# Ordering of the rotary-table loads, the last token-group load and the first key copy against the weight ring whose memory they reuse

A Trainium2 kernel in raw Bass, reviewed for correctness before it was run.

## The reference

~~~python
import jax, jax.numpy as jnp
from jax import lax
import numpy as np
D_MODEL = 1024
BATCH = 1
SEQ = 256
DEPTH = 1
DEC_BATCH = 1
DEC_SEQ = 1024
PAST_LEN = 512
GRID_W = 64
HEAD_DIM = 64
ATTN_SCALE = HEAD_DIM ** -0.5
EPS = 1e-6
NA_HEADS = 8
NA_WIDTH = NA_HEADS * HEAD_DIM
NA_KH = 8
NA_KW = 16
NA_QCB = 16
NA_KCB = 32
NA_NCB = GRID_W // NA_QCB
WA_Q_HEADS = 8
WA_KV_HEADS = 2
WA_GROUP = WA_Q_HEADS // WA_KV_HEADS
WA_WIDTH = WA_Q_HEADS * HEAD_DIM
WA_KV_WIDTH = WA_KV_HEADS * HEAD_DIM
WINDOW = 128
WA_BLOCK = 128
ROPE_HALF = HEAD_DIM // 2
ROPE_BASE = 10000.0
IN_SPLITS = (NA_WIDTH, NA_WIDTH, NA_WIDTH, NA_WIDTH,
             WA_WIDTH, WA_KV_WIDTH, WA_KV_WIDTH, WA_WIDTH,
             D_MODEL, D_MODEL)
D_IN = 4 * NA_WIDTH + 2 * WA_WIDTH + 2 * WA_KV_WIDTH + 2 * D_MODEL
kernel_name = "hybrid_natten_swa_diffusion_step"
def _rmsnorm(x):
    xf = x.astype(jnp.float32)
    return (xf * lax.rsqrt(jnp.mean(xf * xf, axis=-1, keepdims=True) + EPS)).astype(x.dtype)
def _modulation(cvec, w_ada, b_ada):
    m = jax.nn.silu(cvec) @ w_ada + b_ada
    return m[..., :D_MODEL], m[..., D_MODEL:2 * D_MODEL], m[..., 2 * D_MODEL:]
def _project(x, shift, scale, w_in):
    h = _rmsnorm(x) * (1.0 + scale) + shift
    p = h @ w_in
    outs, off = [], 0
    for w in IN_SPLITS:
        outs.append(p[..., off:off + w])
        off += w
    return outs
def _merge(x, oa, za, ob, zb, ga, gb, gate, w_br_a, w_br_b, w_out):
    ya = (oa * jax.nn.silu(za)) @ w_br_a
    yb = (ob * jax.nn.silu(zb)) @ w_br_b
    h = jax.nn.sigmoid(ga) * ya + jax.nn.sigmoid(gb) * yb
    return x + gate * (h @ w_out)
def _softmax_f32(s):
    return jax.nn.softmax(s.astype(jnp.float32), axis=-1)
def _axial_rope(x):
    T = x.shape[1]
    t = jnp.arange(T)
    row = (t // GRID_W).astype(jnp.float32)
    col = (t % GRID_W).astype(jnp.float32)
    inv = ROPE_BASE ** (-jnp.arange(0, ROPE_HALF, 2, dtype=jnp.float32) / ROPE_HALF)
    n = ROPE_HALF // 2
    def rot(xh, pos):
        ang = pos[:, None] * inv[None, :]
        cos = jnp.cos(ang)[:, None, :].astype(x.dtype)
        sin = jnp.sin(ang)[:, None, :].astype(x.dtype)
        x1, x2 = xh[..., :n], xh[..., n:]
        return jnp.concatenate([x1 * cos - x2 * sin, x1 * sin + x2 * cos], axis=-1)
    return jnp.concatenate([rot(x[..., :ROPE_HALF], row), rot(x[..., ROPE_HALF:], col)], axis=-1)
def _dense_attn(q, k, v):
    s = jnp.einsum('bqhd,bkhd->bhqk', q, k).astype(jnp.float32) * ATTN_SCALE
    p = _softmax_f32(s).astype(v.dtype)
    o = jnp.einsum('bhqk,bkhd->bqhd', p, v)
    return o.reshape(q.shape[0], q.shape[1], -1)
def _dense_sink_gqa(q, k, v, sink):
    s = jnp.einsum('bqkgd,bskd->bkgqs', q, k).astype(jnp.float32) * ATTN_SCALE
    sink_col = jnp.broadcast_to(sink.reshape(WA_KV_HEADS, WA_GROUP)[None, :, :, None, None].astype(jnp.float32),
                                s.shape[:-1] + (1,))
    p = _softmax_f32(jnp.concatenate([s, sink_col], axis=-1))[..., :-1].astype(v.dtype)
    o = jnp.einsum('bkgqs,bskd->bqkgd', p, v)
    return o.reshape(q.shape[0], q.shape[1], -1)
def _neighbourhood_attn(q, k, v, ck, cv, rpb):
    B, T, H, Dh = q.shape
    rows = T // GRID_W
    kh = min(NA_KH, rows)
    r = jnp.arange(rows)
    row_start = jnp.clip(r - kh // 2, 0, rows - kh)
    row_idx = row_start[:, None] + jnp.arange(kh)
    j = jnp.arange(NA_NCB)
    kcol_start = jnp.clip(j * NA_QCB - (NA_KCB - NA_QCB) // 2, 0, GRID_W - NA_KCB)
    kcol_idx = kcol_start[:, None] + jnp.arange(NA_KCB)
    qcol = j[:, None] * NA_QCB + jnp.arange(NA_QCB)
    win_start = jnp.clip(qcol - NA_KW // 2, 0, GRID_W - NA_KW)
    kc = kcol_idx[:, None, :]
    col_ok = (kc >= win_start[..., None]) & (kc < win_start[..., None] + NA_KW)
    dr = row_idx - r[:, None]
    dc = jnp.clip(kc - qcol[..., None], -(NA_KW - 1), NA_KW - 1)
    bias = rpb[:, dr[:, None, None, :, None] + NA_KH - 1, dc[None, :, :, None, :] + NA_KW - 1]
    bias = bias.astype(jnp.float32)
    bias = jnp.where(col_ok[None, None, :, :, None, :], bias, -jnp.inf)
    bias = bias.transpose(1, 2, 0, 3, 4, 5).reshape(rows, NA_NCB, H, NA_QCB, kh * NA_KCB)
    qg = q.reshape(B, rows, NA_NCB, NA_QCB, H, Dh)
    kgrid = k.reshape(B, rows, GRID_W, H, Dh)
    vgrid = v.reshape(B, rows, GRID_W, H, Dh)
    ri = row_idx[:, None, :, None]
    ci = kcol_idx[None, :, None, :]
    kb = kgrid[:, ri, ci].reshape(B, rows, NA_NCB, kh * NA_KCB, H, Dh)
    vb = vgrid[:, ri, ci].reshape(B, rows, NA_NCB, kh * NA_KCB, H, Dh)
    s_nb = jnp.einsum('brjqhd,brjkhd->brjhqk', qg, kb).astype(jnp.float32) * ATTN_SCALE + bias[None]
    s_ctx = jnp.einsum('brjqhd,bshd->brjhqs', qg, ck).astype(jnp.float32) * ATTN_SCALE
    p = _softmax_f32(jnp.concatenate([s_nb, s_ctx], axis=-1)).astype(v.dtype)
    nk = kh * NA_KCB
    o = (jnp.einsum('brjhqk,brjkhd->brjqhd', p[..., :nk], vb)
         + jnp.einsum('brjhqs,bshd->brjqhd', p[..., nk:], cv))
    return o.reshape(B, T, H * Dh)
def _window_sink_gqa(q, k, v, ck, cv, sink):
    B, T = q.shape[0], q.shape[1]
    nb = T // WA_BLOCK
    P = ck.shape[1]
    qb = q.reshape(B, nb, WA_BLOCK, WA_KV_HEADS, WA_GROUP, HEAD_DIM)
    pad = ((0, 0), (WA_BLOCK, WA_BLOCK), (0, 0), (0, 0))
    kp = jnp.pad(k, pad).reshape(B, nb + 2, WA_BLOCK, WA_KV_HEADS, HEAD_DIM)
    vp = jnp.pad(v, pad).reshape(B, nb + 2, WA_BLOCK, WA_KV_HEADS, HEAD_DIM)
    kband = jnp.concatenate([kp[:, :-2], kp[:, 1:-1], kp[:, 2:]], axis=2)
    vband = jnp.concatenate([vp[:, :-2], vp[:, 1:-1], vp[:, 2:]], axis=2)
    blk = jnp.arange(nb)
    qpos = blk[:, None] * WA_BLOCK + jnp.arange(WA_BLOCK)
    kpos = blk[:, None] * WA_BLOCK - WA_BLOCK + jnp.arange(3 * WA_BLOCK)
    ok = ((jnp.abs(kpos[:, None, :] - qpos[:, :, None]) <= WINDOW)
          & (kpos >= 0)[:, None, :] & (kpos < T)[:, None, :])
    s_nb = jnp.einsum('bnqkgd,bnskd->bnkgqs', qb, kband).astype(jnp.float32) * ATTN_SCALE
    s_nb = jnp.where(ok[None, :, None, None], s_nb, -jnp.inf)
    s_ctx = jnp.einsum('bnqkgd,bskd->bnkgqs', qb, ck).astype(jnp.float32) * ATTN_SCALE
    sink_col = jnp.broadcast_to(sink.reshape(WA_KV_HEADS, WA_GROUP)[None, None, :, :, None, None].astype(jnp.float32),
                                s_nb.shape[:-1] + (1,))
    p = _softmax_f32(jnp.concatenate([s_nb, s_ctx, sink_col], axis=-1)).astype(v.dtype)
    nk = 3 * WA_BLOCK
    o = (jnp.einsum('bnkgqs,bnskd->bnqkgd', p[..., :nk], vband)
         + jnp.einsum('bnkgqs,bskd->bnqkgd', p[..., nk:nk + P], cv))
    return o.reshape(B, T, WA_WIDTH)
def _context_layer(x, c_ctx, w_ada, b_ada, w_in, sink, w_br_a, w_br_b, w_out):
    B, S, _ = x.shape
    shift, scale, gate = _modulation(c_ctx, w_ada, b_ada)
    qa, ka, va, za, qb, kb, vb, zb, ga, gb = _project(x, shift, scale, w_in)
    qa = qa.reshape(B, S, NA_HEADS, HEAD_DIM)
    ka = ka.reshape(B, S, NA_HEADS, HEAD_DIM)
    va = va.reshape(B, S, NA_HEADS, HEAD_DIM)
    qb = qb.reshape(B, S, WA_KV_HEADS, WA_GROUP, HEAD_DIM)
    kb = kb.reshape(B, S, WA_KV_HEADS, HEAD_DIM)
    vb = vb.reshape(B, S, WA_KV_HEADS, HEAD_DIM)
    oa = _dense_attn(qa, ka, va)
    ob = _dense_sink_gqa(qb, kb, vb, sink)
    y = _merge(x, oa, za, ob, zb, ga, gb, gate, w_br_a, w_br_b, w_out)
    return y, ka, va, kb, vb
def _latent_layer(x, c, ck_a, cv_a, ck_b, cv_b, w_ada, b_ada, w_in, rpb, sink, w_br_a, w_br_b, w_out):
    B, T, _ = x.shape
    shift, scale, gate = _modulation(c, w_ada, b_ada)
    qa, ka, va, za, qb, kb, vb, zb, ga, gb = _project(x, shift[:, None], scale[:, None], w_in)
    qa = qa.reshape(B, T, NA_HEADS, HEAD_DIM)
    ka = ka.reshape(B, T, NA_HEADS, HEAD_DIM)
    va = va.reshape(B, T, NA_HEADS, HEAD_DIM)
    qb = _axial_rope(qb.reshape(B, T, WA_Q_HEADS, HEAD_DIM)).reshape(B, T, WA_KV_HEADS, WA_GROUP, HEAD_DIM)
    kb = _axial_rope(kb.reshape(B, T, WA_KV_HEADS, HEAD_DIM))
    vb = vb.reshape(B, T, WA_KV_HEADS, HEAD_DIM)
    oa = _neighbourhood_attn(qa, ka, va, ck_a, cv_a, rpb)
    ob = _window_sink_gqa(qb, kb, vb, ck_b, cv_b, sink)
    return _merge(x, oa, za, ob, zb, ga, gb, gate[:, None], w_br_a, w_br_b, w_out)
def setup_inputs(seed: int = 0) -> dict:
    key = jax.random.key(seed)
    ks = jax.random.split(key, 20)
    f32 = jnp.float32
    nrm = lambda k, shp, s: jax.random.normal(k, shp, f32) * s
    return {
        "x_prompt": nrm(ks[0], (BATCH, SEQ, D_MODEL), 1.0),
        "x_sample": nrm(ks[1], (DEC_BATCH, DEC_SEQ, D_MODEL), 1.0),
        "cache_a_k": nrm(ks[2], (DEC_BATCH, DEPTH, PAST_LEN, NA_HEADS, HEAD_DIM), 1.0),
        "cache_a_v": nrm(ks[3], (DEC_BATCH, DEPTH, PAST_LEN, NA_HEADS, HEAD_DIM), 1.0),
        "cache_b_k": nrm(ks[4], (DEC_BATCH, DEPTH, PAST_LEN, WA_KV_HEADS, HEAD_DIM), 1.0),
        "cache_b_v": nrm(ks[5], (DEC_BATCH, DEPTH, PAST_LEN, WA_KV_HEADS, HEAD_DIM), 1.0),
        "c": nrm(ks[6], (DEC_BATCH, D_MODEL), 1.0),
        "c_ctx": nrm(ks[7], (D_MODEL,), 1.0),
        "w_ada": nrm(ks[8], (DEPTH, D_MODEL, 3 * D_MODEL), D_MODEL ** -0.5),
        "b_ada": nrm(ks[9], (DEPTH, 3 * D_MODEL), 0.02),
        "w_in": nrm(ks[10], (DEPTH, D_MODEL, D_IN), D_MODEL ** -0.5),
        "rpb_a": nrm(ks[11], (DEPTH, NA_HEADS, 2 * NA_KH - 1, 2 * NA_KW - 1), 0.1),
        "sink_b": nrm(ks[12], (DEPTH, WA_Q_HEADS), 0.5),
        "w_br_a": nrm(ks[13], (DEPTH, NA_WIDTH, D_MODEL), NA_WIDTH ** -0.5),
        "w_br_b": nrm(ks[14], (DEPTH, WA_WIDTH, D_MODEL), WA_WIDTH ** -0.5),
        "w_out": nrm(ks[15], (DEPTH, D_MODEL, D_MODEL), D_MODEL ** -0.5),
        "final_norm_g": 1.0 + nrm(ks[16], (D_MODEL,), 0.02),
    }
def reference(x_prompt, x_sample, cache_a_k, cache_a_v, cache_b_k, cache_b_v, c, c_ctx,
              w_ada, b_ada, w_in, rpb_a, sink_b, w_br_a, w_br_b, w_out, final_norm_g):
    xp, xs = x_prompt, x_sample
    new_ak, new_av, new_bk, new_bv = [], [], [], []
    for l in range(DEPTH):
        xp, ka, va, kb, vb = _context_layer(xp, c_ctx, w_ada[l], b_ada[l], w_in[l], sink_b[l],
                                            w_br_a[l], w_br_b[l], w_out[l])
        new_ak.append(ka)
        new_av.append(va)
        new_bk.append(kb)
        new_bv.append(vb)
        xs = _latent_layer(xs, c, cache_a_k[:, l], cache_a_v[:, l], cache_b_k[:, l], cache_b_v[:, l],
                           w_ada[l], b_ada[l], w_in[l], rpb_a[l], sink_b[l], w_br_a[l], w_br_b[l], w_out[l])
    y_prompt = _rmsnorm(xp) * final_norm_g
    y_sample = _rmsnorm(xs) * final_norm_g
    new_a_k = jnp.stack(new_ak, axis=1)
    new_a_v = jnp.stack(new_av, axis=1)
    new_b_k = jnp.stack(new_bk, axis=1)
    new_b_v = jnp.stack(new_bv, axis=1)
    return (y_prompt, y_sample, new_a_k, new_a_v, new_b_k, new_b_v)
_drawn_inputs = setup_inputs
def setup_inputs(seed=0):
    import zlib
    import numpy as np
    out = dict(_drawn_inputs(seed))
    spreads = {}
    factors = {'cache_a_k': 3.364,
     'cache_a_v': 3.015,
     'cache_b_k': 3.808,
     'cache_b_v': 3.406,
     'rpb_a': 64.0,
     'sink_b': 28.856,
     'final_norm_g': 8.197}
    for name, (base, spread) in spreads.items():
        noise = np.random.default_rng([zlib.crc32(name.encode()), seed]).standard_normal(out[name].shape)
        drawn = base * np.exp(spread * noise) if base else spread * noise
        out[name] = __import__('jax').numpy.asarray(drawn.astype(out[name].dtype))
    for name, factor in factors.items():
        out[name] = (out[name] * factor).astype(out[name].dtype)
    return out
~~~

## The kernel before

This version failed with a data race:

~~~text
RaceCondition: Single-core race (core 0)
WRITE(cos) without proper synchronization with prior op WRITE(wada) that updates ring_in5 to 48, but this WRITE only waited on ring_in5 >= 32. Both are SDMA packets (numbered per (queue, engine) ring, over the whole run, in the order their producers registered them): prior is packets on HWDGE queue of SP (qSPDynamicHW) engines 0,1,2,3,4,5,6,7,8,9,10,11,12,13,14,15 (#26 on engine 0); current is packets on HWDGE queue of SP (qSPDynamicHW) engines 0,1,2,3,4,5,6,7,8,9,10,11,12,13,14,15 (#28 on engine 0): same ring (engine 0), but no packet from #26 up to (not including) #28 carries DMB or WB, and  [cut]
Prior Instruction I-92 :  SP DMACopy wait:S[ada_used]>=10 out=[dt.float32@wada_set+5120:[[6144, 128], [320, 3], [1, 320]]] in=[dt.float32@in_w_v_set+2240:[[5120, 128], [640, 3], [1, 320]]] queue=qSPDynamicHW mode=Copy oob_is_err=True cce_op=AluOpType.bypass single_packet=False ant_dge_precooked=True  update:S[ring_in5]+=16
Current Instruction I-96 :  SP DMACopy wait:S[ada_used]>=16 out=[dt.float32@cos_set:[[1024, 128], [1, 1024]]] in=[dt.float32@in_cos_set:[[1024, 128], [1, 1024]]] queue=qSPDynamicHW mode=Copy oob_is_err=True cce_op=AluOpType.bypass single_packet=False ant_dge_precooked=True  update:S[table_in]+=16
~~~

Parts that the change does not touch are left out, as marked.

~~~python
from contextlib import ExitStack
import numpy as np
import concourse.bass as bass
from concourse import mybir
F32 = mybir.dt.float32
F32R = mybir.dt.float32r
ALU = mybir.AluOpType
ACT = mybir.ActivationFunctionType
AX = mybir.AxisListType
P = 128
D = 1024
KD = D // P
LAT, PROMPT = 1024, 256
TOK = LAT + PROMPT
PAST = 512
HD = 64
GRID_W = 64
ROWS = LAT // GRID_W
NA_HEADS, NA_KH, NA_KW = 8, 8, 16
QR, QC = 8, 16
KR, KC = 12, 32
NCB = GRID_W // QC
KC0 = [min(max(j * QC - (KC - QC) // 2, 0), GRID_W - KC) for j in range(NCB)]
BIAS_TYPE = [0, 1, 1, 2]
TYPE_BLOCK = [0, 1, 3]
TYPE_OFF = [KC0[j] - j * QC for j in TYPE_BLOCK]
BR, BC = 16, 48
WINDOW = 128
NB = KR * KC
SW = PAST + NB
PAIRS = 4
EPS = 1e-6
QSCALE = -(HD ** -0.5)
BIG = 1e30
VH = 10
UNIT = 320
UNITS = TOK // UNIT
GROUPS = [(0, 512), (512, 512), (1024, 256)]
GATE_BLOCKS = 24
GPP = 3
STEPS = 10
CHUNKS = [1, 1] + [4] * 8
CHUNK0 = [sum(CHUNKS[:s]) for s in range(STEPS)]
NCHUNK = sum(CHUNKS)
def split_mm(eng, out, lhs, rhs, n_k):
    for k in range(n_k):
        for i, (a, b) in enumerate(((0, 0), (0, 1), (1, 0))):
            mm = eng.matmul(out, lhs(a, k), rhs(b, k), start=(k == 0 and i == 0), stop=(k == n_k - 1 and i == 2))
    return mm
def front(nc, io, block, left, right, right_later, ident, scol, hm, wv, wkb, wt, wraw, craw, w_in, w_hi, w_lo):
    def sem(name):
        return nc.alloc_semaphore(name=name)
    ccol, bcol, modf, ss, rms, rstd, epsc = left["ccol"], left["bcol"], left["modf"], left["ss"], left["rms"], left["rstd"], left["epsc"]
    x1, x2, h32, pick = left["x1"], left["x2"], left["h32"], left["pick"]
    wada, x0 = right["wada"], right["x0"]
    cos, sin, raw, swp, rot = (right_later[n] for n in ("cos", "sin", "raw", "swp", "rot"))
    kst, vst, vout, kout, gw = (right_later[n] for n in ("kst", "vst", "vout", "kout", "gw"))
    mod_ps, t_ps, k_ps, v_ps = (right_later[n] for n in ("mod_ps", "t_ps", "k_ps", "v_ps"))
    junk = left["junk"]
    modrow = h32[0:2, :, :]
    gacc = x1[:, 2:4, :]
    grow = sin[0:2, :]
    XG = [(0, 4), (4, 4), (8, 2)]
    CHUNK = [(g, k) for g in range(3) for k in range(KD)]
    TT = TOK // P
    HW = VH * HD // 2
    VK = [(0, 3), (3, 3), (6, 2)]
    UNITS_V = [(t, 0) for t in range(4)] + [(t, 1) for t in range(4)] + [(t, n) for t in range(4, TT) for n in range(2)]
    TILE_AT = [13, 15, 18]
    TILE_SLOT = [2, 0, 1]
    GATE_AT = 9
    RING = 8
    SHIFT, KEYS, VALUES0, SCALE, VALUES1 = 0, 8, 9, 12, 20
    small_in, ident_in, eps_set, pick_set, table_in = (
        sem(n) for n in ("small_in", "ident_in", "eps_set", "pick_set", "table_in"))
    x_in = [sem(f"x_in{g}") for g in range(3)]
    ring_in = [sem(f"ring_in{i}") for i in range(RING)]
    silu_done, ada_used, mod_row, mod_col, mod_ready = (
        sem(n) for n in ("silu_done", "ada_used", "mod_row", "mod_col", "mod_ready"))
    sq_done, rms_done, rstd_done, xn_done, xt_done = (
        sem(n) for n in ("sq_done", "rms_done", "rstd_done", "xn_done", "xt_done"))
    h_done, hi_done, lo_done, wv_hi, wv_lo, wk_hi, wk_lo = (
        sem(n) for n in ("h_done", "hi_done", "lo_done", "wv_hi", "wv_lo", "wk_hi", "wk_lo"))
    k_mm, k_raw, k_swp, k_cos, k_sin, k_rot, k_hi, k_lo, k_copy, k_out = (
        sem(n) for n in ("k_mm", "k_raw", "k_swp", "k_cos", "k_sin", "k_rot", "k_hi", "k_lo", "k_copy", "k_out"))
    mm_done, v_hi, v_lo, v_copy, vo_out = (sem(n) for n in ("v_mm", "v_hi", "v_lo", "v_copy", "vo_out"))
    v_out = [sem(f"v_out{i}") for i in range(4)]
    wg_in = [sem(f"wg_in{i}") for i in range(2)]
    gb_in, g_acc, g_mm, g_row, g_out = (sem(n) for n in ("gb_in", "g_acc", "g_mm", "g_row", "g_out"))
    def x(g):
        return (x0, x1, x2)[g]
    def ring(n):
        s = n % RING
        return wada[:, s, :] if s < 6 else x2[:, s - 6, :]
    def ring_wait(eng, n):
        eng.wait_ge(ring_in[n % RING], 16 * (n // RING + 1))
    def values_raw(n):
        k0, nk = VK[n % 3]
        return ring(VALUES0 + n if n < 3 else VALUES1 + n - 3)[:, 0:nk * HW].rearrange("p (k c) -> p k c", c=HW)
    def values_split(n, part):
        k0, nk = VK[n % 3]
        return wv[:, part, k0:k0 + nk, (n // 3) * HW:(n // 3 + 1) * HW]
    def wgate(kg):
        return (gw, craw)[kg % 2]
    def tokens(g):
        return XG[g][0] * P, XG[g][1] * P
    @block.sync
    def _(sp):
        def load_x(g):
            t0, n = XG[g]
            sp.dma_start(x(g)[:, :, :], io["x"][t0 * P:(t0 + n) * P, :].rearrange("(t p) d -> p t d", p=P)
                         ).then_inc(x_in[g], 16)
        def load_ada(half, k):
            n = (SHIFT, SCALE)[half] + k
            if n >= SCALE and n - RING < KEYS:
                sp.wait_ge(ada_used, n - RING + 1)
            elif n >= SCALE and n - RING == KEYS:
                sp.wait_ge(wk_lo, 1)
            elif n >= SCALE:
                sp.wait_ge(wv_lo, n - RING - VALUES0 + 1)
            sp.dma_start(ring(n), io["w_ada"][k * P:(k + 1) * P, half * D:(half + 1) * D]).then_inc(ring_in[n % RING], 16)
        def load_keys():
            sp.wait_ge(ada_used, KEYS - RING + 1)
            sp.dma_start(ring(KEYS), io["w_kb"]).then_inc(ring_in[KEYS % RING], 16)
        def load_v(m):
            n = VALUES0 + m if m < 3 else VALUES1 + m - 3
            used = n - RING if n < SCALE else KD + n - RING - SCALE
            sp.wait_ge(ada_used, used + 1)
            k0, nk = VK[m % 3]
            sp.dma_start(values_raw(m), io["w_v"][:, k0:k0 + nk, (m // 3) * HW:(m // 3 + 1) * HW]
                         ).then_inc(ring_in[n % RING], 16)
        def load_gate(kg):
            if kg >= 2:
                sp.wait_ge(g_acc, 2 * (kg - 1))
            sp.dma_start(wgate(kg)[:, :], io["w_ada"][kg * P:(kg + 1) * P, 2 * D:3 * D]).then_inc(wg_in[kg % 2], 16)
        def load_tile(n):
            src = (io["w_gate"][0], io["w_q"][0], io["w_ka"][0])[n]
            if n > 0:
                sp.wait_ge(w_lo, n)
            sp.dma_start(wraw[:, :], src).then_inc(w_in, 16)
        def store_v(u):
            t, n = UNITS_V[u]
            if t >= 8:
                e = t - 8
                sp.wait_ge(v_copy, 2 * e + n + 1)
                if n == 0:
                    sp.dma_start(io["new_av"][e * P:(e + 1) * P, 0:HW], vout[:, e, 0:HW]).then_inc(vo_out, 16)
                else:
                    sp.dma_start(io["new_av"][e * P:(e + 1) * P, HW:], vout[:, e, HW:8 * HD]).then_inc(vo_out, 16)
                    sp.dma_start(io["new_bv"][e * P:(e + 1) * P, :], vout[:, e, 8 * HD:]).then_inc(vo_out, 16)
            sp.wait_ge(v_lo, u + 1)
            sp.dma_start(io["v_d"][t * P:(t + 1) * P, n * 2 * HW:(n + 1) * 2 * HW],
                         vst[:, u % 4, :, :].rearrange("p h c -> p (h c)").bitcast(F32)).then_inc(v_out[u % 4], 16)
        sp.dma_start(ccol[:, :, :], io["c_col"]).then_inc(small_in, 16)
        sp.dma_start(bcol[:, :], io["b_col"]).then_inc(small_in, 16)
        for k in range(4):
            load_ada(0, k)
        sp.dma_start(ident[:, :], io["ident"]).then_inc(ident_in, 16)
        load_x(0)
        for k in range(4, KD):
            load_ada(0, k)
        load_keys()
        for m in range(3):
            load_v(m)
        for k in range(KD):
            load_ada(1, k)
        load_x(1)
        for m in range(3, 6):
            load_v(m)
        sp.wait_ge(ada_used, 2 * KD)
        sp.dma_start(cos[:, :], io["cos"]).then_inc(table_in, 16)
        sp.dma_start(sin[:, :], io["sin"]).then_inc(table_in, 16)
        sp.wait_ge(wv_lo, 6)
        load_x(2)
        sp.wait_ge(xn_done, XG[1][0])
        load_gate(0)
        load_gate(1)
        for u in range(GATE_AT + 2):
            store_v(u)
        sp.wait_ge(k_sin, 2)
        sp.dma_start(grow, io["b_gate"].to_broadcast([2, D])).then_inc(gb_in, 16)
        load_gate(2)
        sp.wait_ge(lo_done, len(CHUNK))
        load_tile(0)
        load_gate(3)
        store_v(11)
        load_gate(4)
        store_v(12)
        load_gate(5)
        store_v(13)
        load_tile(1)
        load_gate(6)
        store_v(14)
        load_gate(7)
        store_v(15)
        load_tile(2)
        for u in range(16, 2 * TT):
            store_v(u)
            if u == 17:
                sp.wait_ge(k_copy, 1)
                sp.dma_start(io["new_bk"], kout[:, :]).then_inc(k_out, 16)
                sp.wait_ge(k_lo, 3)
                for part in range(2):
                    for kv in range(2):
                        sp.dma_start(io["kb_d"][kv, part], kst[kv * HD:(kv + 1) * HD, part, :].bitcast(F32)
                                     ).then_inc(k_out, 16)
        sp.wait_ge(g_row, 1)
        sp.dma_start(io["gate_d"], grow).then_inc(g_out, 16)
        for i in range(4):
            sp.wait_ge(v_out[i], 16 * 2 * TT // 4)
        sp.wait_ge(vo_out, 96)
        sp.wait_ge(k_out, 80)
        sp.wait_ge(g_out, 16)
    @block.gpsimd
    def _(pool):
        pool.memset(epsc[:, :], EPS).then_inc(eps_set, 1)
        pool.memset(pick[:, :], 0.0).then_inc(pick_set, 1)
        pool.wait_ge(pick_set, 1)
        pool.memset(pick[:, 0:1], 1.0).then_inc(pick_set, 1)
        pool.memset(pick[:, 3:4], 1.0).then_inc(pick_set, 1)
    @block.tensor
    def _(pe):
        def modulation(half, k):
            ring_wait(pe, (SHIFT, SCALE)[half] + k)
            for c in range(2):
                mm = pe.matmul(v_ps[0:2, 2 * half + c, :], scol[:, k, :],
                               ring((SHIFT, SCALE)[half] + k)[:, c * 512:(c + 1) * 512],
                               start=(k == 0), stop=(k == KD - 1))
            mm.then_inc(ada_used, 1)
        def columns(half):
            for b in range(KD):
                if b % 4 == 0:
                    pe.wait_ge(mod_row, 2 * half + b // 4 + 1)
                blk = half * KD + b
                mm = pe.transpose(mod_ps[:, 2 * blk:2 * blk + 2], modrow[:, b // 4, (b % 4) * P:(b % 4 + 1) * P],
                                  ident[0:2, 0:2])
            mm.then_inc(mod_col, 1)
        def transposed(i):
            g, k = CHUNK[i]
            pe.wait_ge(xn_done, XG[g][0] + XG[g][1])
            if i >= 2:
                pe.wait_ge(h_done, i - 1)
            for t in range(XG[g][1]):
                mm = pe.transpose(t_ps[:, i % 2, t * P:(t + 1) * P], x(g)[:, t, k * P:(k + 1) * P], ident[:, :])
            mm.then_inc(xt_done, 1)
        def keys_chunk(g, k):
            t0, n = tokens(g)
            pe.wait_ge(lo_done, g * KD + k + 1)
            for i, (a, b) in enumerate(((0, 0), (0, 1), (1, 0))):
                mm = pe.matmul(k_ps[:, 0:n], wkb[:, a, k * P:(k + 1) * P], hm[:, b, k, t0:t0 + n],
                               start=(k == 0 and i == 0), stop=(k == KD - 1 and i == 2))
            if k == KD - 1:
                mm.then_inc(k_mm, 1)
        def value_unit(u):
            t, n = UNITS_V[u]
            if u == 0:
                pe.wait_ge(wv_lo, 3)
            if u == 4:
                pe.wait_ge(wv_lo, 6)
            pe.wait_ge(lo_done, KD * (1 if t < 4 else 2 if t < 8 else 3))
            if u >= 4:
                pe.wait_ge(v_lo, u - 3)
            split_mm(pe, v_ps[:, u % 4, 0:HW], lambda a, k: hm[:, a, k, t * P:(t + 1) * P],
                     lambda b, k: wv[:, b, k, n * HW:(n + 1) * HW], KD).then_inc(mm_done, 1)
        def gate_sum():
            pe.wait_ge(g_acc, 2 * KD)
            pe.wait_ge(pick_set, 3)
            pe.wait_ge(h_done, len(CHUNK))
            for c in range(2):
                for s in range(2):
                    mm = pe.matmul(t_ps[0:2, c, :], pick[:, 2 * s:2 * s + 2], gacc[:, s, c * 512:(c + 1) * 512],
                                   start=(s == 0), stop=(s == 1))
            mm.then_inc(g_mm, 1)
        pe.wait_ge(silu_done, 1)
        for k in range(KD):
            modulation(0, k)
        pe.wait_ge(ident_in, 16)
        for k in range(4):
            modulation(1, k)
        columns(0)
        for k in range(4, KD - 1):
            modulation(1, k)
        transposed(0)
        transposed(1)
        modulation(1, KD - 1)
        columns(1)
        pe.wait_ge(wk_lo, 1)
        for k in range(KD):
            if 1 <= k < KD - 1:
                transposed(k + 1)
            keys_chunk(0, k)
        for u in range(3):
            value_unit(u)
        for j in range(4):
            transposed(KD + 2 * j)
            transposed(KD + 2 * j + 1)
            value_unit(3 + j)
        value_unit(7)
        pe.wait_ge(k_raw, 1)
        for k in range(KD):
            keys_chunk(1, k)
        for j in range(4):
            value_unit(8 + j)
            transposed(2 * KD + 2 * j)
            transposed(2 * KD + 2 * j + 1)
        for u in range(12, 16):
            value_unit(u)
        pe.wait_ge(k_raw, 2)
        for k in range(KD):
            keys_chunk(2, k)
        value_unit(16)
        value_unit(17)
        gate_sum()
        value_unit(18)
        value_unit(19)
    @block.scalar
    def _(act):
        def square(g, t):
            n = XG[g][0] + t
            if t == 0:
                act.wait_ge(x_in[g], 16)
            if n > 0:
                act.wait_ge(sq_done, n)
            act.activation(junk[:, :], x(g)[:, t, :], ACT.Square, accum_out=ss[:, n:n + 1]).then_inc(sq_done, 1)
        def root(g):
            t0, n = XG[g]
            act.wait_ge(sq_done, t0 + n)
            act.activation(rms[:, t0:t0 + n], ss[:, t0:t0 + n], ACT.Sqrt, bias=epsc[:, 0:1], scale=1.0 / D
                           ).then_inc(rms_done, 1)
        def values_high(m):
            ring_wait(act, VALUES0 + m if m < 3 else VALUES1 + m - 3)
            act.activation(values_split(m, 0), values_raw(m), ACT.Copy).then_inc(wv_hi, 1)
        def modulate(i):
            g, k = CHUNK[i]
            n, stream = XG[g][1] * P, int(g == 2)
            act.wait_ge(xt_done, i + 1)
            if i >= 2:
                act.wait_ge(lo_done, i - 1)
            act.activation(h32[:, i % 2, 0:n], t_ps[:, i % 2, 0:n], ACT.Identity,
                           bias=modf[:, k, stream:stream + 1], scale=modf[:, KD + k, stream:stream + 1]
                           ).then_inc(h_done, 1)
        def keys(g):
            n = tokens(g)[1]
            act.wait_ge(k_mm, g + 1)
            if g == 0:
                act.wait_ge(ada_used, 2 * KD)
            if g == 1:
                act.wait_ge(k_swp, 1)
            if g == 2:
                act.wait_ge(k_lo, 2)
            act.activation((rot if g == 2 else raw)[:, 0:n], k_ps[:, 0:n], ACT.Copy).then_inc(k_raw, 1)
        def value(u):
            t, n = UNITS_V[u]
            act.wait_ge(mm_done, u + 1)
            if u >= 4:
                act.wait_ge(v_out[u % 4], (u // 4) * 16)
            if t >= 8:
                act.activation(vout[:, t - 8, n * HW:(n + 1) * HW], v_ps[:, u % 4, 0:HW], ACT.Copy).then_inc(v_copy, 1)
            act.activation(vst[:, u % 4, :, 0:HD], v_ps[:, u % 4, 0:HW].rearrange("p (h c) -> p h c", c=HD), ACT.Copy
                           ).then_inc(v_hi, 1)
            if u in TILE_AT:
                i = TILE_AT.index(u)
                act.wait_ge(w_in, 16 * (i + 1))
                if i == 2:
                    act.wait_ge(g_mm, 1)
                act.activation(wt[:, TILE_SLOT[i], 0, :], wraw[:, :], ACT.Copy).then_inc(w_hi, 1)
        act.wait_ge(small_in, 32)
        act.activation(scol[:, :, :], ccol[:, :, :], ACT.Silu).then_inc(silu_done, 1)
        act.wait_ge(eps_set, 1)
        for t in range(XG[0][1]):
            square(0, t)
        root(0)
        ring_wait(act, KEYS)
        act.activation(wkb[:, 0, :], ring(KEYS), ACT.Copy).then_inc(wk_hi, 1)
        for m in range(3):
            values_high(m)
        act.wait_ge(ada_used, 2 * KD)
        act.wait_ge(mod_col, 1)
        act.activation(modrow[:, 0, :], v_ps[0:2, 2, :], ACT.Copy).then_inc(mod_row, 1)
        act.wait_ge(mod_ready, 2)
        for i in range(KD):
            modulate(i)
        for t in range(XG[1][1]):
            square(1, t)
        root(1)
        for m in range(3, 6):
            values_high(m)
        keys(0)
        for u in range(3):
            value(u)
        for j in range(4):
            modulate(KD + 2 * j)
            modulate(KD + 2 * j + 1)
            value(3 + j)
        for t in range(XG[2][1]):
            square(2, t)
        root(2)
        value(7)
        keys(1)
        for j in range(4):
            value(8 + j)
            modulate(2 * KD + 2 * j)
            modulate(2 * KD + 2 * j + 1)
        for u in range(12, 16):
            value(u)
        keys(2)
        for u in range(16, 2 * TT):
            value(u)
    @block.vector
    def _(dve):
        def normalise(g):
            t0, n = XG[g]
            dve.wait_ge(rms_done, g + 1)
            dve.reciprocal(rstd[:, t0:t0 + n], rms[:, t0:t0 + n]).then_inc(rstd_done, 1)
            dve.wait_ge(rstd_done, g + 1)
            for t in range(n):
                dve.tensor_scalar(x(g)[:, t, :], x(g)[:, t, :], rstd[:, t0 + t:t0 + t + 1], None, ALU.mult
                                  ).then_inc(xn_done, 1)
        def values_low(m):
            dve.wait_ge(wv_hi, m + 1)
            dve.tensor_tensor(values_split(m, 1), values_raw(m), values_split(m, 0).bitcast(F32), ALU.subtract
                              ).then_inc(wv_lo, 1)
        def parts(i):
            g, k = CHUNK[i]
            t0, n = tokens(g)
            dve.wait_ge(h_done, i + 1)
            dve.tensor_copy(hm[:, 0, k, t0:t0 + n], h32[:, i % 2, 0:n]).then_inc(hi_done, 1)
            dve.wait_ge(hi_done, i + 1)
            dve.tensor_tensor(hm[:, 1, k, t0:t0 + n], h32[:, i % 2, 0:n], hm[:, 0, k, t0:t0 + n].bitcast(F32),
                              ALU.subtract).then_inc(lo_done, 1)
        def keys(g):
            t0, n = tokens(g)
            dve.wait_ge(k_raw, g + 1)
            if g < 2:
                dve.wait_ge(table_in, 32)
                dve.tensor_tensor(rot[:, :], raw[:, :], cos[:, t0:t0 + n], ALU.mult).then_inc(k_cos, 1)
                dve.stream_shuffle(swp[:, :], raw[:, :], SWAP16).then_inc(k_swp, 1)
                dve.wait_ge(k_swp, g + 1)
                dve.tensor_tensor(swp[:, :], swp[:, :], sin[:, t0:t0 + n], ALU.mult).then_inc(k_sin, 1)
                dve.wait_ge(k_sin, g + 1)
                dve.wait_ge(k_cos, g + 1)
                dve.tensor_tensor(rot[:, :], rot[:, :], swp[:, :], ALU.add).then_inc(k_rot, 1)
                dve.wait_ge(k_rot, g + 1)
            else:
                dve.tensor_copy(kout[:, :], rot[:, 0:n]).then_inc(k_copy, 1)
            dve.tensor_copy(kst[:, 0, t0:t0 + n], rot[:, 0:n]).then_inc(k_hi, 1)
            dve.wait_ge(k_hi, g + 1)
            dve.tensor_tensor(kst[:, 1, t0:t0 + n], rot[:, 0:n], kst[:, 0, t0:t0 + n].bitcast(F32), ALU.subtract
                              ).then_inc(k_lo, 1)
        def value(u):
            dve.wait_ge(v_hi, u + 1)
            dve.tensor_tensor(vst[:, u % 4, :, HD:], v_ps[:, u % 4, 0:HW].rearrange("p (h c) -> p h c", c=HD),
                              vst[:, u % 4, :, 0:HD].bitcast(F32), ALU.subtract).then_inc(v_lo, 1)
            if u in TILE_AT:
                i = TILE_AT.index(u)
                dve.wait_ge(w_hi, i + 1)
                dve.tensor_tensor(wt[:, TILE_SLOT[i], 1, :], wraw[:, :], wt[:, TILE_SLOT[i], 0, :].bitcast(F32),
                                  ALU.subtract).then_inc(w_lo, 1)
            if GATE_AT <= u < GATE_AT + KD:
                gate_product(u - GATE_AT)
        def gate_product(kg):
            dve.wait_ge(wg_in[kg % 2], 16 * (kg // 2 + 1))
            for s in range(2):
                if kg == 0:
                    dve.wait_ge(xt_done, 2 * KD)
                    dve.tensor_scalar(gacc[:, s, :], wgate(kg)[:, :], scol[:, kg, s:s + 1], None, ALU.mult
                                      ).then_inc(g_acc, 1)
                else:
                    dve.wait_ge(g_acc, 2 * (kg - 1) + s + 1)
                    dve.scalar_tensor_tensor(out=gacc[:, s, :], in0=wgate(kg)[:, :], scalar=scol[:, kg, s:s + 1],
                                             in1=gacc[:, s, :], op0=ALU.mult, op1=ALU.add).then_inc(g_acc, 1)
        mods = mod_ps[:, 0:4 * KD].rearrange("p (b s) -> p b s", s=2)
        bias = bcol[:, :].rearrange("p (b o) -> p b o", o=1)
        normalise(0)
        dve.wait_ge(small_in, 32)
        dve.wait_ge(ada_used, KD)
        for c in range(2):
            dve.tensor_copy(modrow[:, c, :], v_ps[0:2, c, :]).then_inc(mod_row, 1)
        dve.wait_ge(wk_hi, 1)
        dve.tensor_tensor(wkb[:, 1, :], ring(KEYS), wkb[:, 0, :].bitcast(F32), ALU.subtract).then_inc(wk_lo, 1)
        for m in range(3):
            values_low(m)
        dve.wait_ge(mod_col, 1)
        dve.tensor_tensor(modf[:, 0:KD, :], mods[:, 0:KD, :], bias[:, 0:KD, :].to_broadcast([P, KD, 2]), ALU.add
                          ).then_inc(mod_ready, 1)
        dve.wait_ge(ada_used, 2 * KD)
        dve.wait_ge(mod_row, 3)
        dve.tensor_copy(modrow[:, 1, :], v_ps[0:2, 3, :]).then_inc(mod_row, 1)
        dve.wait_ge(mod_col, 2)
        dve.scalar_tensor_tensor(out=modf[:, KD:, :], in0=mods[:, KD:, :], scalar=1.0,
                                 in1=bias[:, KD:, :].to_broadcast([P, KD, 2]), op0=ALU.add, op1=ALU.add
                                 ).then_inc(mod_ready, 1)
        for i in range(KD):
            parts(i)
        normalise(1)
        for m in range(3, 6):
            values_low(m)
        for u in range(3):
            value(u)
        for j in range(4):
            parts(KD + 2 * j)
            parts(KD + 2 * j + 1)
            value(3 + j)
        keys(0)
        normalise(2)
        value(7)
        keys(1)
        for j in range(4):
            value(8 + j)
            parts(2 * KD + 2 * j)
            parts(2 * KD + 2 * j + 1)
        for u in range(12, 16):
            value(u)
        keys(2)
        for u in range(16, 2 * TT):
            value(u)
        dve.wait_ge(gb_in, 16)
        dve.wait_ge(g_mm, 1)
        dve.tensor_tensor(grow, t_ps[0:2, :, :].rearrange("p a b -> p (a b)"), grow, ALU.add).then_inc(g_row, 1)
SWAP16 = [(i + 16) % 32 for i in range(32)]
def pairs(nc, io, hm, ident, wt, wraw, craw, w_in, w_hi, w_lo, branch):
    A = branch == "a"
    with ExitStack() as ctx:
        def sb(name, shape, dt=F32):
            return ctx.enter_context(nc.sbuf_tensor(f"{name}_{branch}", shape, dt))
        def ps(name, shape):
            return ctx.enter_context(nc.psum_tensor(f"{name}_{branch}", shape, F32))
        def sem(name):
            return nc.alloc_semaphore(name=f"{name}_{branch}")
        q1 = sb("q1", [P, 2, TOK], F32R)
        q2 = sb("q2", [P, 2, TOK], F32R)
        kk = sb("kk", [P, 2, TOK], F32R)
        kc = sb("kc", [P, 2, PAST], F32R)
        CH = 2 if A else 1
        vc = sb("vc", [P, PAST // P, CH, 2 * HD], F32R)
        vw = sb("vw", [P, 16 if A else 8, CH * 2 * HD], F32R)
        vp = sb("vp", [P, 2, CH * 2 * HD], F32R)
        pr = sb("pr", [P, 2, NB + PAST + NB])
        pt = sb("pt", [P, 2, 14 * P], F32R)
        ost = sb("ost", [P, TOK])
        gst = sb("gst", [P, 2, UNIT])
        otmp = sb("otmp", [P, 2 * P])
        mn = sb("mn", [P, 2])
        nm = sb("nm", [P, 2])
        mx = sb("mx", [P, 2])
        den = sb("den", [P, 2])
# ... lines 547 to 565 left out
        PROJ = 2 if A else 1
        TILES = PROJ + GPP
        SLOT = [0, 1, 2, 0, 1] if A else [0, 2, 1, 2]
        BEFORE = 3 if A else 3 + 5 * PAIRS
        if A:
            SPLITS = [(3, 0, 1), (4, 0, 2), (2, 1, 6), (0, 1, 9), (1, 1, STEPS)]
            READY = [BEFORE - 1, BEFORE, BEFORE - 2, BEFORE + 1, BEFORE + 2]
        else:
            SPLITS = [(2, 0, 1), (0, 1, 2), (3, 0, 5), (1, 1, STEPS)]
            READY = [BEFORE - 2, BEFORE, BEFORE + 1, BEFORE + 3]
        NG = PROJ * 3
        if A:
            PROJECTED = [(0, 0, 0), (0, 1, 1), (0, 2, 2), (1, 2, 3), (1, 0, 1), (1, 1, 3)]
        else:
            PROJECTED = [(0, 2, 0), (0, 0, 1), (0, 1, 3)]
        O_STORES = 1 if A else 2
        EARLY = None if A else 2
        PROMPT_READY = 4 if A else 1
        COMB_FREE = [0, 0, 6, 10, 12, 14]
# ... lines 585 to 1162 left out
def finish(nc, io):
    with ExitStack() as ctx:
        def sb(name, shape, dt=F32):
            return ctx.enter_context(nc.sbuf_tensor(f"{name}_f", shape, dt))
        def sem(name):
            return nc.alloc_semaphore(name=f"{name}_f")
        CT = 256
        CHUNKS_ = TOK // CT
        PIECES = 4
        GSLOTS = 4
# ... lines 1173 to 1183 left out
        b_ps = ctx.enter_context(nc.psum_tensor("b_ps", [P, 2, 2, 512], F32))
        y_ps = ctx.enter_context(nc.psum_tensor("y_ps", [P, 2, D], F32))
# ... lines 1186 to 1197 left out
        WT = 2 * KD
        DVE_TILES = [m for m in range(WT) if m < KD or m % 2 == 0]
        POOL_TILES = [m for m in range(WT) if m not in DVE_TILES]
        EXTRA = [[3], [4, 5], [6], [7, 8], [9], [10, 11], [12], [13, 14], [15]]
# ... lines 1202 to 1446 left out
def build(nc, io):
    w_in, w_hi, w_lo = (nc.alloc_semaphore(name=n) for n in ("w_in", "w_hi", "w_lo"))
    before = nc.snapshot_sems()
    def sb(stack, name, shape, dt=F32, side="left"):
        return stack.enter_context(nc.sbuf_tensor(name, shape, dt, side=side))
    def ps(stack, name, shape):
        return stack.enter_context(nc.psum_tensor(name, shape, F32))
# ... lines 1454 to 1484 left out
def constants():
# ... lines 1486 to 1507 left out
    c["cos"] = np.tile(np.concatenate([cos, cos], 1).reshape(HD, LAT), (2, 1))
    c["sin"] = np.tile(np.concatenate([-sin, sin], 1).reshape(HD, LAT), (2, 1))
# ... lines 1510 to 1543 left out
SCRATCH = {"v_d": [TOK, VH * 2 * HD], "kb_d": [2, 2, HD, TOK], "gates_d": [GATE_BLOCKS, P, TOK],
           "o_d": [KD, P, TOK], "gate_d": [2, D]}
OUTS = {"y": [TOK, D], "new_ak": [PAIRS, P, PROMPT], "new_av": [PROMPT, 8 * HD], "new_bk": [P, PROMPT],
        "new_bv": [PROMPT, 2 * HD]}
def kernel(**inputs):
# ... lines 1549 to 1553 left out
    for name, a in arrays.items():
        io[name[3:]] = nc.dram_tensor(name, list(a.shape), mybir.dt.from_np(a.dtype), kind="ExternalInput").ap()
    for name, shape in SCRATCH.items():
        io[name] = nc.dram_tensor(name, shape, F32, kind="Internal").ap()
    for name, shape in OUTS.items():
        io[name] = nc.dram_tensor(name, shape, F32, kind="ExternalOutput").ap()
# ... lines 1560 to 1567 left out
~~~

## The change

The front phase streams modulation, key and value weights through an eight-slot ring in `wada` and `x2`, and the space of `wada` and `x0` is later reused by `cos`, `sin`, `raw` and other late buffers. The change holds the table loads and the first key copy until the last value-weight piece has been split, signalled by `wv_lo` reaching 6. The third token group, which lands in the last two ring slots, is queued directly after that wait and ahead of the tables.

~~~diff
--- before.py
+++ after.py
@@ -166,13 +166,12 @@
             load_ada(1, k)
         load_x(1)
         for m in range(3, 6):
             load_v(m)
-        sp.wait_ge(ada_used, 2 * KD)
+        sp.wait_ge(wv_lo, 6)
+        load_x(2)
         sp.dma_start(cos[:, :], io["cos"]).then_inc(table_in, 16)
         sp.dma_start(sin[:, :], io["sin"]).then_inc(table_in, 16)
-        sp.wait_ge(wv_lo, 6)
-        load_x(2)
         sp.wait_ge(xn_done, XG[1][0])
         load_gate(0)
         load_gate(1)
         for u in range(GATE_AT + 2):
@@ -342,9 +341,9 @@
         def keys(g):
             n = tokens(g)[1]
             act.wait_ge(k_mm, g + 1)
             if g == 0:
-                act.wait_ge(ada_used, 2 * KD)
+                act.wait_ge(wv_lo, 6)
             if g == 1:
                 act.wait_ge(k_swp, 1)
             if g == 2:
                 act.wait_ge(k_lo, 2)
~~~

## The check

The check is the build for the chip, then a run in the instruction-level simulator with its race detector on. The run must end, and the outputs must be finite and agree with the reference within bounds. The ways it can end:

A. it passes
B. a data race: two accesses to the same memory (SBUF, PSUM or DRAM) that nothing orders, a PSUM bank conflict among them
C. a semaphore race: a wait that different increments can meet, or an increment or clear that is not ordered with a wait and can change what the wait sees
D. deadlock or hang: instructions wait on each other for ever, whether the build finds the cycle, the simulator stops, or the run times out
E. NaN or inf turns up in an output or on the way
F. wrong values: finite, but they differ from the reference by more than the check allows
G. a read of memory that was never written or still holds another tile's data, or an access out of bounds
H. the build refuses the kernel: no space, an operand or instruction that the hardware rules do not allow, or a check of the builder such as low-precision accumulation
I. the chip stops the program with an error

## The review, before the run

**The reported race.** With `n % RING`, the ring entries are shift 0–7, keys 8, values 9–11, scale 12–19 and values 20–22. Slot 5 holds n = 5, 13 and 21. The failing write to `cos` had waited only for `ada_used >= 16`, which says nothing about n = 21 (value piece m = 4).

`wv_lo >= 6` closes this:
- `values_high(4)` on ScalarE waits for `ring_in[5] >= 48`.
- `values_low(4)` waits for `wv_hi >= 5`.
- `wv_lo` is incremented only by VectorE, in order, so 6 means all six pieces have landed and been read by both engines.

The same transitive ordering already protects n = 17..19, which wait only on `wv_lo`.

**The removed `ada_used` wait.** Slots 0–3 (n = 16..19) and slot 7 (n = 15, in `x2[:, 1, :]`) are last read by PE. `load_x(2)` overwrites slot 7 and needs `ada_used >= 12`, while SP itself has waited only for 11, in `load_v(5)`. VectorE, however, runs `dve.wait_ge(ada_used, 2 * KD)` before `values_low(3)`. So `wv_lo >= 6` carries `ada_used >= 16`, and this is safe.

**`x0` reuse.** `values_low(5)` follows `parts(7)`. That needs `h_done >= 8`, hence `xt_done >= 8`, so every transpose out of `x0` is done. The late buffers can lie anywhere in `wada` or `x0`:
- `raw` and `vst` are written by ScalarE after the new wait in `keys(0)`.
- `rot`, `swp` and `kst` are written by VectorE after its own `values_low(5)`.
- `gw` is loaded by SP after the same wait.

**Deadlock.**
- VectorE reaches `values_low(5)` without `table_in`, `k_raw` or `x_in[2]`.
- ScalarE issues `values_high(3..5)` before `keys(0)`.
- `load_x(1)` and the value loads precede SP's wait. `table_in` is first needed in VectorE `keys(0)`, after `value(6)`.
- Gate loads: `load_gate(2)` needs `g_acc >= 2`, set at `value(9)`. SP has by then stored units through 10. Later pairs step consistently up to `load_gate(7)`, which needs 12, set at `value(14)`.
- Tiles: `load_tile(0)` needs `lo_done >= 24`, and `parts(23)` needs gate load 2, issued earlier.

**Counts.** `table_in` gets 2 × 16 and is waited at 32. `vo_out` gets 6 × 16 = 96. `k_out` gets 5 × 16 = 80. Each `v_out[i]` gets 5 × 16 = 80. `pick_set` reaches 3 and `g_acc` reaches 16. No semaphore gains a second unordered producer.

**Key chain.** `raw` is rewritten after `k_swp >= 1`, `rot` by ScalarE after `k_lo >= 2`, and `k_ps` by PE after `k_raw`. `sin[0:2]` is reused as `grow` only after `k_sin >= 2`.

**PSUM.** `t_ps` is guarded by `h_done`. `v_ps` is guarded by `v_lo`, and VectorE reads after ScalarE through `v_hi`. The modulation rows in `v_ps` are drained before `lo_done >= 8` lets `value_unit(0)` start.

**Least trusted place.** `mod_ps` is one bank. `columns(1)` starts on `mod_row >= 3`, which ScalarE raises. VectorE's read of `mods[:, 0:KD]` is signalled by `mod_ready` 1, which those first four transposes do not wait for.

The columns are disjoint (16–31 against 0–15), but the Trainium skill's PSUM page says different addresses in one bank and quadrant still collide. In time they are far apart. The read follows `mod_col` 1 at once, while `mod_row` 3 needs four more 512 KiB weight loads and their matmuls. A checker comparing bytes, or real overlap, stays quiet. One demanding formal order per bank would object. The earlier run may have stopped before this point.

**Values.** Arithmetic, shapes, indices and dtypes are unchanged, and `cos` and `sin` are fully loaded before use. No new uninitialised read appears. The allocation code is not shown, so the overlaps are inferred from the race message and the buffer sizes.

Chances: A 64, B 21, C 2, D 4, E 1, F 4, G 2, H 1, I 1.

Forecast: A

## The result

The version failed with a data race.

~~~text
PsumBankConflict: PSUM bank conflict (core 0): PE WRITE(mod_ps) and the earlier DVE READ(mod_ps) both use PSUM bank 0, partitions 0-31, and nothing orders them: the earlier instruction is DVE instruction #12 and engine PE is only synchronized with DVE instructions through #11. Two engines may not access one 2048-byte PSUM bank within the same 32-partition quadrant at the same time, reads included and whether or not their bytes overlap (here partitions 0-127 on DVE and 0-127 on PE): the bank is one single-ported RAM per partition and the hardware does not arbitrate. On trn2 the NEFF runs to completion and NRT reports TRAINIUM_NC_ERROR_TYPE_PSUM_COLLISION (NRT_EXEC_COMPLETED_WITH_ERR, code 1004), a colliding read can return corrupted data and a colliding Activation or DVE write is mostly dropped; measured for every pairing of a PE write, an Activation read or write and a DVE read or write in one block, clean across quadrants and across banks. Order the two with a semaphore wait, or put them on different banks. (neuron-cc's scheduler fences such pairs, in a pass concourse does not run; Tile serializes the accesses to each PSUM bank.)
Prior Instruction I-1236 : DVE TensorTensor wait:S[mod_col]>=1 out=[dt.float32@modf_set:[[32, 128], [1, 16]]] in=[dt.float32@mod_ps_set:[[512, 128], [1, 16]], dt.float32@bcol_set:[[16, 128], [1, 8], [0, 2]]] op=AluOpType.add  update:S[mod_ready]++1
Current Instruction I-268 :  PE Matmult wait:S[mod_row]>=3 out=[dt.float32@mod_ps_set+16:[[512, 128], [1, 2]]] in=[dt.float32@ident_sb_set:[[128, 2], [1, 2]], dt.float32@h32_set:[[1024, 2], [1, 128]]] start_tensor_calc=True stop_tensor_calc=True is_transpose=True tile_size=(32, 128) tile_position=(0, 0) 
~~~

## The repair

A later version passed the same check. Against the failing version:

~~~diff
--- before.py
+++ after.py
@@ -221,18 +221,20 @@
     def _(pe):
         def modulation(half, k):
             ring_wait(pe, (SHIFT, SCALE)[half] + k)
             for c in range(2):
                 mm = pe.matmul(v_ps[0:2, 2 * half + c, :], scol[:, k, :],
                                ring((SHIFT, SCALE)[half] + k)[:, c * 512:(c + 1) * 512],
                                start=(k == 0), stop=(k == KD - 1))
             mm.then_inc(ada_used, 1)
         def columns(half):
+            if half == 1:
+                pe.wait_ge(mod_ready, 1)
             for b in range(KD):
                 if b % 4 == 0:
                     pe.wait_ge(mod_row, 2 * half + b // 4 + 1)
                 blk = half * KD + b
                 mm = pe.transpose(mod_ps[:, 2 * blk:2 * blk + 2], modrow[:, b // 4, (b % 4) * P:(b % 4 + 1) * P],
                                   ident[0:2, 0:2])
             mm.then_inc(mod_col, 1)
         def transposed(i):
             g, k = CHUNK[i]
~~~

## Why

**The fault.** `mod_ps` is used twice, once per modulation half, and lies in a single bank. Nothing orders the start of the second use on PE, its first four transposes, after VectorE's read of the first.

- `columns(0)` on PE writes columns 0–15 and raises `mod_col` to 1.
- VectorE then reads them: `dve.tensor_tensor(modf[:, 0:KD, :], mods[:, 0:KD, :], ...)`, which increments `mod_ready`.
- `columns(1)` on PE writes columns 16–31. Before its first transpose it waits only for `pe.wait_ge(mod_row, 2 * half + b // 4 + 1)`, which is `mod_row >= 3`.

The message names exactly this pair. With `half` 1 and `b` 0, `blk` is 8 and the write starts at column 16, printed as `mod_ps_set+16`. The columns are disjoint from those read, but the bank and the partitions are the same.

**Why PE knows VectorE only through #11.** Counting VectorE from the start:
- `normalise(0)` issues one reciprocal and four multiplies, 1–5.
- The two `modrow` copies are 6 and 7.
- The low part of `wkb` is 8.
- Three `values_low` calls are 9–11.
- The read of `mods` is 12.

PE's last news from VectorE comes through the weight ring. `modulation(1, KD - 1)` waits for n = 19. SP loaded that entry after `sp.wait_ge(wv_lo, n - RING - VALUES0 + 1)`, which is `wv_lo >= 3`, instruction 11.

The third `mod_row` increment adds nothing. ScalarE raises it after `ada_used` and `mod_col`, and PE itself produces both. `mod_ready` 1, the increment on instruction 12, is not awaited before `columns(1)`.

**Relation to the change.** None of these lines was edited, so the fault was already present. In the earlier version the `cos` load was released at `ada_used >= 16`. `columns(1)` needs `mod_row >= 3`, which ScalarE raises only after that same count plus one copy. That fits the earlier run, which stopped at the `cos` race without reporting the bank conflict.

In the changed version `cos` waits for `wv_lo >= 6`. VectorE reaches that only after `parts(7)`, well past `columns(1)`. This failing run consequently says nothing about whether the `cos` race is cured. The later passing run does, because its diff leaves the new `wv_lo` waits in place.

**The repair.** The two added lines, `if half == 1:` and `pe.wait_ge(mod_ready, 1)`, make PE wait for instruction 12 to complete before it writes the bank again. The diff contains nothing else, and the later version passed.

It is a real cure: the wait is on the reader's own completion increment. The count is unambiguous. The second increment of `mod_ready` follows `mod_col >= 2`, which `columns(1)` itself raises, so only the first read can satisfy it.

It adds no cycle. On PE, `columns(0)` stands before the new wait. Instruction 12 needs `mod_col >= 1` from there, plus earlier VectorE work that never waits for `columns(1)`.

**Not settled.** No run shows the two instructions overlapping in time. The evidence shows only that nothing orders them.

## On a chip

By the Trainium skill's PSUM page, a PE write and a VectorE read that meet in one bank and quadrant raise a collision error, and the read can return wrong data even when the columns are disjoint. Here an actual meeting looks unlikely from the code: PE's last weight load before `columns(1)` is issued only after VectorE instruction 11, and instruction 12 follows 11 directly on VectorE, with its `mod_col` wait met by PE work earlier than that matmul. That margin is timing only, and no chip run is shown.

## The review in hindsight

The review found the cause, down to `mod_ps`, the `mod_row >= 3` wait and the missing `mod_ready` 1, but chose A and left B at 21.

The step that went wrong is "A checker comparing bytes, or real overlap, stays quiet. One demanding formal order per bank would object." It left the kind of checker open and then let distance in time decide. Ending B of the check already counts a PSUM bank conflict that nothing orders, and the earlier message points the same way: it faulted `cos` because the write "only waited on ring_in5 >= 32", a judgement on waits rather than on overlap. The review's own citation that different addresses in one bank collide removed the defence of disjoint columns.

"The earlier run may have stopped before this point" could have been made firmer from the code. The old `cos` load was released at `ada_used >= 16`, while `columns(1)` needs a further ScalarE copy after that count. The earlier run was therefore no evidence of safety.

"The read follows `mod_col` 1 at once" was also unchecked. In VectorE's order the `wkb` subtraction and three `values_low` calls stand before it. Counting VectorE's instructions from the start and tracing PE's waits gives instruction 12 against PE's knowledge through 11.

The closing of the `cos` race through `wv_lo >= 6` was right; the later version passed with those waits in place.

## What to carry to other kernels

When one PSUM bank is written in rounds by PE and read between rounds by another engine, make the next round's first write wait on the reader's completion semaphore, even if the columns differ. Trace what the writer actually knows about the reader through its other waits; here the chain stopped one instruction short. A large gap in time is not an order, and the race detector judges order. When a run stopped at one race, accesses later in that run are unchecked, so fixing the first race can expose an older one.
